# A change to a kernel

A Trainium2 kernel in raw Bass. Each change is traced through the code before it is run; then its result is given, and at the end why.

## The inputs

From the reference program:

~~~python
D_MODEL = 1024
BATCH = 1
SEQ = 512
DEPTH = 2
DEC_BATCH = 8
DEC_SEQ = 8
PAST_LEN = 2048
PAGE_SIZE = 128
HEAD_DIM = 64
MIX_WIDTH = 3 * D_MODEL // 4
MEM_WIDTH = D_MODEL - MIX_WIDTH
MEM_HEADS = MEM_WIDTH // HEAD_DIM
N_MEM = 256
N_HEADS = MIX_WIDTH // HEAD_DIM
KV_HEADS = 4
GROUP = N_HEADS // KV_HEADS
KV_WIDTH = KV_HEADS * HEAD_DIM
CONV_WIDTH = 3
CMP_BLOCK = 32
CMP_STRIDE = 16
SEL_BLOCK = 64
N_SEL = 16
WINDOW = 512
ROT_DIM = HEAD_DIM // 4
ROPE_THETA = 500000.0
NORM_EPS = 1e-6
FORCE_BONUS = 1e4
Q_BLOCK = 64
N_CONV_LAYERS = (DEPTH + 1) // 2
N_NSA_LAYERS = DEPTH // 2
CONV_SPLITS = (MEM_WIDTH, MEM_WIDTH, MIX_WIDTH, MIX_WIDTH, MIX_WIDTH, MIX_WIDTH)
NSA_SPLITS = (MEM_WIDTH, MEM_WIDTH, MIX_WIDTH) + (KV_WIDTH,) * 6 + (3 * N_HEADS, MIX_WIDTH)
CONV_IN = sum(CONV_SPLITS)
NSA_IN = sum(NSA_SPLITS)
kernel_name = 'hybrid_shortconv_nsa_memory_decoder_step'
_drawn_inputs = setup_inputs
def setup_inputs(seed: int = 0) -> dict:
    key = jax.random.key(seed)
    ks = jax.random.split(key, 24)
    f32 = jnp.float32
    n_pages = PAST_LEN // PAGE_SIZE
    n_used = DEC_BATCH * n_pages
    n_pool = n_used + max(1, n_used // 4)
    w_keep = min(WINDOW, PAST_LEN)
    def nrm(k, shape, s=1.0):
        return s * jax.random.normal(k, shape, f32)
    page_table = jax.random.permutation(ks[6], n_pool)[:n_used].reshape(DEC_BATCH, n_pages).astype(jnp.int32)
    return {
        'x_prompt': nrm(ks[0], (BATCH, SEQ, D_MODEL)),
        'x_sample': nrm(ks[1], (DEC_BATCH, DEC_SEQ, D_MODEL)),
        'mem_prompt': nrm(ks[2], (BATCH, N_MEM, D_MODEL)),
        'cache_mem_kv': nrm(ks[3], (DEPTH, DEC_BATCH, N_MEM, 2, MEM_HEADS, HEAD_DIM)),
        'cache_cmp_kv': nrm(ks[4], (N_NSA_LAYERS, n_pool, PAGE_SIZE, 2, KV_HEADS, HEAD_DIM)),
        'cache_sel_kv': nrm(ks[5], (N_NSA_LAYERS, n_pool, PAGE_SIZE, 2, KV_HEADS, HEAD_DIM)),
        'page_table': page_table,
        'state_conv': nrm(ks[7], (N_CONV_LAYERS, DEC_BATCH, CONV_WIDTH - 1, MIX_WIDTH)),
        'state_win_kv': nrm(ks[8], (N_NSA_LAYERS, DEC_BATCH, w_keep, 2, KV_HEADS, HEAD_DIM)),
        'norm_g': 1.0 + nrm(ks[9], (DEPTH, D_MODEL), 0.1),
        'final_norm_g': 1.0 + nrm(ks[10], (D_MODEL,), 0.1),
        'mem_norm_g': 1.0 + nrm(ks[11], (DEPTH, D_MODEL), 0.1),
        'w_mem_kv': nrm(ks[12], (DEPTH, D_MODEL, 2 * MEM_WIDTH), D_MODEL ** -0.5),
        'w_in_conv': nrm(ks[13], (N_CONV_LAYERS, D_MODEL, CONV_IN), D_MODEL ** -0.5),
        'conv_w': nrm(ks[14], (N_CONV_LAYERS, CONV_WIDTH, MIX_WIDTH), CONV_WIDTH ** -0.5),
        'w_in_nsa': nrm(ks[15], (N_NSA_LAYERS, D_MODEL, NSA_IN), D_MODEL ** -0.5),
        'cmp_pos_w': (CMP_BLOCK ** -0.5) * (1.0 + nrm(ks[16], (N_NSA_LAYERS, 2, CMP_BLOCK, HEAD_DIM), 0.2)),
        'cmp_phi': nrm(ks[17], (N_NSA_LAYERS, 2, HEAD_DIM, HEAD_DIM), HEAD_DIM ** -0.5),
        'w_out': nrm(ks[18], (DEPTH, D_MODEL, D_MODEL), D_MODEL ** -0.5),
    }
def setup_inputs(seed=0):
    import zlib
    import numpy as np
    out = dict(_drawn_inputs(seed))
    spreads = {}
    factors = {'cache_sel_kv': 4.319}
    for name, (base, spread) in spreads.items():
        noise = np.random.default_rng([zlib.crc32(name.encode()), seed]).standard_normal(out[name].shape)
        drawn = base * np.exp(spread * noise) if base else spread * noise
        out[name] = jnp.asarray(drawn.astype(out[name].dtype))
    for name, factor in factors.items():
        out[name] = (out[name] * factor).astype(out[name].dtype)
    return out
~~~

## The kernel

This version passes the check below. Parts that the changes do not touch are left out, as marked.

~~~python
from contextlib import ExitStack
import numpy as np
import concourse.bass as bass
from concourse import mybir
F32 = mybir.dt.float32
I32 = mybir.dt.int32
ALU = mybir.AluOpType
ACT = mybir.ActivationFunctionType
AX = mybir.AxisListType.X
D = 1024
KD = D // 128
SEQ = 512
NB, NT = 8, 8
NS = NB * NT
PT = SEQ // 128
TT = PT + 1
TOK = TT * 128
PAST = 2048
PAGE = 128
NPG = PAST // PAGE
TILE = 4
NTL = NPG // TILE
# ... lines 23 to 35 left out
SCALE = HD ** -0.5
# ... lines 37 to 49 left out
CONV_TILES = 16
OUT0_TILES = 4
PAGE_TILES = NB * NTL
CONV_AT = {"A": (0, 3, 6, 9, 12, 15), "B": (1, 4, 7, 10, 13), "C": (2, 5, 8, 11, 14)}
SUMS_AT = {}
for _c in range(CT):
    for _k, _q in (("A", (_c, 2, 1)), ("B", (_c, 3, 6)), ("C", (_c + 1, 1, 0))):
        if _c < len(CONV_AT[_k]):
# ... lines 58 to 63 stand in the diff
NSA_TURN = {0: 4, 6: 5, 10: 6, 16: 7}
NSA_PHI = {1: 4, 7: 5, 11: 6, 17: 7}
LINKS_OF_TURN = 28
EPS = 1e-6
CONST = {}
CONST_W = 0
for _n, _w in [("ident", 128), ("causal", 128), ("cmp_add", 128), ("cmp_mul", 128), ("same_gt", 128),
               ("new_add", 120), ("win_add", 8), ("chunk", 58), ("chunk4", 226), ("cos", 40), ("sin", 40),
# ... lines 72 to 76 left out
for _n, _w in [("g_mem", 16), ("g_x", 16), ("conv_w", CT * 3), ("state", CT * 16), ("pos0", 128), ("pos1", 128),
# ... lines 78 to 89 left out
for _n, _c in enumerate(CHUNK_ORDER):
    if _c == 5:
        NSA_WORK += [(_n, "half", t, (t,)) for t in range(TT)] + [(_n, "gate", 2 + b, (2 * b, 2 * b + 1)) for b in range(2)]
    elif _c == 0:
        NSA_WORK += [(_n, "gate", b, [(0, 1), (2, 3), (4, 5), (0, 1)][b]) for b in range(4)]
    elif _c == 6:
        NSA_WORK += [(_n, "gate", b, [(0, 1), (2, 3), (4, 5), (0, 1)][b - 4]) for b in range(4, 8)]
    else:
        NSA_WORK += [(_n, "full", t, (t,)) for t in range(TT)]
# ... lines 99 to 126 left out
    def at(self, stride, plus=0):
        return self.i * (self.per * stride) + (self.n * stride + plus)
class Links:
    def __init__(self, eng, sem):
        self.eng, self.sem, self.n, self.i, self.per = eng, sem, 0, None, 0
# ... lines 132 to 144 left out
def build(nc, I, O):
    ctx = ExitStack()
    with ctx:
        def sem(name):
            return ctx.enter_context(nc.semaphore(name))
        arena = ctx.enter_context(nc.sbuf_tensor("arena", [128, ARENA], F32))
        ptab = ctx.enter_context(nc.sbuf_tensor("ptab", [1, NB * NPG], I32))
        PS = ctx.enter_context(nc.psum_tensor("PS", [128, 8, 512], F32))
# ... lines 153 to 158 left out
        X = keep(TT * D).rearrange("p (t c) -> p t c", t=TT)
        HT = keep(KD * TOK).rearrange("p (k c) -> p k c", k=KD)
# ... lines 161 to 167 left out
        Gate = shared[:, SMALL_W + CT * 18:SMALL_W + CT * 18 + TT * 36].rearrange("p (t c) -> p t c", t=TT)
# ... lines 169 to 174 left out
        def at(off, n):
            assert base + off + n <= ARENA, (base, off, n)
            return arena[:, base + off:base + off + n]
# ... lines 178 to 180 left out
        def S(name):
            a, w = SMALL[name]
            return small[:, a:a + w]
        ident = C("ident")
        W = [at(4096 * n, 4096).rearrange("p (k c) -> p k c", k=KD) for n in range(2)]
        P1 = [at(8192 + 2560 * n, 2560).rearrange("p (t c) -> p t c", t=TT) for n in range(5)]
        P1.append(at(20992, 1280).rearrange("p (t c) -> p t c", t=TT))
# ... lines 188 to 195 left out
        memT = [at(15872 + 2048 * l, 2048).rearrange("p (k c) -> p k c", k=KD) for l in range(2)]
        M = at(19968, 2048).rearrange("p (t c) -> p t c", t=2)
        H = [at(22016 + 1024 * n, 1024) for n in range(2)]
        SQ = at(24064, 1024)
# ... lines 200 to 211 left out
        def weighted(T):
            return [at((19056 if T < CONV_TILES else 13312) + 2048 * m, 2048) for m in range(2)]
        def rows_of(T):
            o = 23152 + 1024 * (T % 2) if T < CONV_TILES else (17408, 24064)[T % 2]
# ... lines 216 to 223 left out
        SP = [at(2560 * n, 2560) for n in range(3)]
# ... lines 225 to 251 left out
        HTf = arena[:, TT * D:TT * D + KD * TOK]
        rope_t = [HTf[:, 1280 + 320 * n:1600 + 320 * n] for n in range(4)]
        rs = lambda a, b: stats[:, a:b]
        const_in = sem("const_in")
        mem_in = sem("mem_in")
        x_in = sem("x_in")
        pad_zero = sem("pad_zero")
        x_zero = sem("x_zero")
        w_in = [sem(f"w_in{n}") for n in range(2)]
        wg_in = sem("wg_in")
        product = sem("product")
        squared = sem("squared")
# ... lines 264 to 269 stand in the diff
        kv_taken = sem("kv_taken")
        kt_turned = sem("kt_turned")
        kt_taken = sem("kt_taken")
        kv_out = sem("kv_out")
        chunk_taken = sem("chunk_taken")
        gates_taken = sem("gates_taken")
        cp_half = sem("cp_half")
        sel_set = sem("sel_set")
        c_copied = sem("c_copied")
# ... lines 279 to 297 left out
        out_added = sem("out_added")
# ... lines 299 to 340 left out
        def row_pos(name, s):
            return S(name)[:, HD * s:HD * s + HD].unsqueeze(1).to_broadcast([128, KVH, HD])
        def tile_view(ap):
            return ap.rearrange("p (j g d) -> p j g d", g=KVH, d=HD)
        def tile_pos(name):
            return S(name).rearrange("p (j d) -> p j d", d=HD).unsqueeze(2).to_broadcast([128, 8, KVH, HD])
# ... lines 347 to 386 left out
        Pm = [HTf[:, 2560 + 1024 * n:3584 + 1024 * n].rearrange("p (h m) -> p h m", h=4) for n in range(2)]
        PTm = [[a.rearrange("p (x c) -> p x c", x=4) for a in pair] for pair in
               ((at(20992, 2048), at(23040, 2048)), (QZ.rearrange("p g b m -> p (g b m)"), at(27648, 2048)))]
        MCk = [[HTf[:, 512 * n:512 * n + 512].rearrange("p (m c) -> p m c", m=2) for n in range(4)],
# ... lines 391 to 409 left out
        def _(sp):
# ... lines 411 to 417 left out
            sp.dma_start(X[:, 0:PT, :], I["xp"].rearrange("(t p) c -> p t c", p=128)).then_inc(x_in, 16)
            sp.dma_start(X[0:NS, PT, :], I["xs"]).then_inc(x_in, 16)
# ... lines 420 to 424 left out
            for l in range(2):
                sp.wait_ge(kv_taken, 2 * (l + 1))
                sp.dma_start(O["mem"][l].rearrange("(m p) c -> p m c", p=128), MKV[l]).then_inc(kv_out, 16)
            def load_pages(first, last):
                for T in range(first, last):
# ... lines 430 to 438 left out
            for c in range(CT):
                sp.wait_ge(product, PBASE[B_CONV + c])
                load_w(B_CONV + c + 1)
                load_pages(3 * c + 2, min(3 * c + 5, CONV_TILES + 1))
# ... lines 443 to 453 left out
            sp.wait_ge(cp_phi, CONV_TILES // NTL)
# ... lines 455 to 464 left out
            load_pages(CONV_TILES + 1, CONV_TILES + 2)
            load_pages(CONV_TILES + 2, CONV_TILES + 4)
            sp.wait_ge(product, PBASE[B_N - 1])
            load_w(B_N)
            load_pages(CONV_TILES + 4, CONV_TILES + OUT0_TILES + 2)
            sp.dma_start(O["win_s"][:, 0:WIN - NT, :], I["win"][:, NT:WIN, :]).then_inc(win_copied, 16)
            sp.dma_start(Wg.rearrange("p k c -> p (k c)"), I["wg"]).then_inc(wg_in, 16)
            for n in range(B_N + 1, B_OUT1):
                sp.wait_ge(product, PBASE[n - 1])
                load_w(n)
                first = CONV_TILES + OUT0_TILES + 2 + 4 * (n - B_N - 1)
                load_pages(first, min(first + 4, PAGE_TILES))
# ... lines 477 to 488 left out
            for s, (name, kc, ko, vc, vo) in enumerate((("cmp", 2, 256, 3, 0), ("sel", 3, 256, 4, 0), ("win", 4, 256, 5, 0))):
                for half, (c, o) in enumerate(((kc, ko), (vc, vo))):
                    sp.dma_start(O[name + "_p"][:, half * 256:half * 256 + 256].rearrange("(t p) c -> p t c", p=128),
                                 P1[c][:, 0:PT, o:o + 256]).then_inc(kv_stored, 16)
                    rows = P1[c][0:NS, PT, o:o + 256]
                    if name == "win":
                        for b in range(NB):
                            sp.dma_start(O["win_s"][b, WIN - NT:WIN, half * 256:half * 256 + 256],
                                         P1[c][NT * b:NT * b + NT, PT, o:o + 256]).then_inc(kv_stored, 16)
                    else:
                        sp.dma_start(O[name + "_s"][:, half * 256:half * 256 + 256], rows).then_inc(kv_stored, 16)
# ... lines 500 to 541 left out
            for t in range(TT):
# ... lines 543 to 547 left out
            for n in range(2):
                sp.wait_ge(y_out[n], 16 * ((TT + 1 - n) // 2))
            sp.wait_ge(state_out, 16)
            sp.wait_ge(kv_out, 32)
            sp.wait_ge(win_copied, 16)
        @block.gpsimd
        def _(pool):
# ... lines 555 to 564 left out
            pool.wait_ge(h_turned, 14)
# ... lines 566 to 570 left out
            for c in range(CT):
                if c >= 2:
                    pool.wait_ge(conv_y, c - 1)
                state = S("state")[:, 16 * c:16 * c + 16].rearrange("p (b c) -> p b c", b=NB)
# ... lines 575 to 578 left out
            pool.wait_ge(h_turned, 24)
            nc.gpsimd.memset(P1all[NS:128, 2560:].rearrange("p (n t c) -> p n t c", n=4, t=TT)[:, :, PT, :], 0.0).then_inc(pad_zero, 1)
# ... lines 581 to 587 left out
            def rope(c, h0, nh):
                v = P1[c][:, :, 64 * h0:64 * (h0 + nh)].rearrange("p t (h d) -> p t h d", h=nh)
                x1, x2 = v[:, :, :, 0:8], v[:, :, :, 8:16]
                cs, sn = [C(k).rearrange("p (t d) -> p t d", t=TT).unsqueeze(2).to_broadcast([128, TT, nh, 8])
                          for k in ("cos", "sin")]
                tmp = [r[:, 0:TT * nh * 8].rearrange("p (t h d) -> p t h d", t=TT, h=nh) for r in rope_t]
# ... lines 594 to 618 left out
            nc.gpsimd.memset(HT[:, 2:8, SEQ + NS:TOK], 0.0).then_inc(ht_zero, 1)
# ... lines 620 to 635 left out
                    quad_load(pool, t + 1, 0, range(2, 4), sa_hi)
        @block.scalar
        def _(act):
            def norm_act(tiles, first, number):
                for j, src in enumerate(tiles):
                    if number == 0:
                        act.wait_ge(mem_in, 16)
                    elif number == 1:
# ... lines 644 to 654 stand in the diff
                                     ACT.Sqrt).then_inc(root, 1)
                act.wait_ge(rstd, number + 1)
            tiles0 = [M[:, 0, :], M[:, 1, :]] + [X[:, t, :] for t in range(TT)]
            def scale_rows(first, last):
                for j in range(first, last):
# ... lines 660 to 665 stand in the diff
            scale_rows(2, 4)
            for l in range(2):
                for m in range(2):
                    act.wait_ge(product, 2 * l + m + 1)
                    nc.scalar.copy(MKV[l][:, m, :], PS[:, 2 * l + m, :]).then_inc(kv_taken, 1)
            for l in range(2):
                act.wait_ge(kt_turned, l + 1)
                nc.scalar.copy(KTm[l].rearrange("p g m -> p (g m)"), PS[:, 4 + l, :]).then_inc(kt_taken, 1)
            scale_rows(4, 7)
            for i in range(C0_BLOCKS):
                act.wait_ge(product, PBASE[B_C0] + i + 1)
                dst, g = (MQT[0], i) if i < 2 else (MGT[0], i - 2)
                scale = SCALE if i < 2 else 0.5
                nc.scalar.activation(dst[:, g, 0:384], PS[:, 2 * i, 0:384], ACT.Copy, scale=scale)
                ins = nc.scalar.activation(dst[:, g, 384:576], PS[:, 2 * i + 1, 0:192], ACT.Copy, scale=scale)
                if i >= 2:
                    nc.scalar.activation(GE0[g][:, 0:384], PS[:, 2 * i, 0:384], ACT.Tanh, scale=0.5)
                    ins = nc.scalar.activation(GE0[g][:, 384:576], PS[:, 2 * i + 1, 0:192], ACT.Tanh, scale=0.5)
                ins.then_inc(chunk_taken, 1)
            def copy_rows(b):
                for r in range(2):
                    act.wait_ge(cp_sum, 2 * b + r + 1)
                    nc.scalar.copy(CR[r], PS[:, 6 + r, :]).then_inc(cp_rows, 1)
# ... lines 689 to 696 left out
            for c in range(CT):
# ... lines 698 to 700 left out
                if c == 4:
                    copy_rows(2)
# ... lines 703 to 710 left out
                if c in (1, 5):
                    b = 0 if c == 1 else 3
                    copy_rows(b)
# ... lines 714 to 718 left out
                nc.scalar.activation(E[:, 0:384], PS[:, 3, 0:384], ACT.Tanh, scale=0.5).then_inc(z_exp, 1)
                act.wait_ge(b_used, c + 1)
                nc.scalar.activation(E[:, 384:576], PS[:, 5, 192:384], ACT.Tanh, scale=0.5).then_inc(z_exp, 1)
                if c == 2:
                    copy_rows(1)
            def mem_act(l):
# ... lines 725 to 727 left out
                else:
                    act.wait_ge(sig_done, SILUS + 1)
                    act.wait_ge(product, P_GATES + TT)
                def exps(n):
# ... lines 732 to 735 left out
                    for h in range(4):
                        nc.scalar.activation(Pm[pr][:, h, :], PS[:, 2 * pr + h % 2, 256 * (h // 2):256 * (h // 2) + 256],
                                             ACT.Exp, bias=rs(60 + 8 * pr + h, 61 + 8 * pr + h),
                                             accum_out=rs(76 + 8 * pr + h, 77 + 8 * pr + h)).then_inc(ma_p, 1)
# ... lines 740 to 749 left out
                def sample_exps(p):
# ... lines 751 to 753 left out
                    for i in range(2):
                        b = 2 * p + i
                        ins = nc.scalar.activation(SPs[l][b % 4], PS[:, 6 + i, 0:256], ACT.Exp,
                                                   bias=rs(100 + b % 4, 101 + b % 4), accum_out=rs(104 + b, 105 + b))
# ... lines 758 to 774 left out
                keys(4)
                keys(5)
                sample_exps(1)
                probs(5)
                probs(7)
                sample_exps(2)
                keys(6)
                keys(7)
                sample_probs(1)
# ... lines 784 to 793 stand in the diff
                    act.wait_ge(pad_zero, 4)
                if j >= 2:
                    act.wait_ge(sig_done, j - 1)
                nc.scalar.activation(GEz[j % 2], silu_of(j), ACT.Tanh).then_inc(sig_exp, 1)
            for e, (n, kind, i, banks) in enumerate(NSA_WORK):
                c = CHUNK_ORDER[n]
                act.wait_ge(product, PBASE[B_N] + e + 1)
                if kind == "gate":
                    dst = MQT[1][:, i, :] if c == 0 and i < 2 else silu_of(i - 2 if c == 0 else i)
                    scale = SCALE if c == 0 and i < 2 else 0.5
                    nc.scalar.activation(dst[:, 0:384], PS[:, banks[0], 0:384], ACT.Copy, scale=scale)
                    ins = nc.scalar.activation(dst[:, 384:576], PS[:, banks[1], 0:192], ACT.Copy, scale=scale)
                elif kind == "half":
# ... lines 807 to 811 left out
                elif i < PT:
# ... lines 813 to 817 left out
                if e in NSA_SUMS and NSA_SUMS[e] % NTL == NTL - 1:
                    copy_rows(NSA_SUMS[e] // NTL)
# ... lines 820 to 827 left out
            act.wait_ge(product, P_GATES + TT)
            nc.scalar.activation(Gate[:, :, :], PS[:, 5, 0:180].rearrange("p (t c) -> p t c", t=TT), ACT.Tanh,
                                 scale=0.5).then_inc(gates_taken, 1)
            mem_act(1)
            for j in range(10):
                act.wait_ge(r_turned, j + 1)
                if j < 6:
                    nc.scalar.activation(QT[:, j // 2, j % 2, :], PS[:, j % 4, :], ACT.Copy, scale=-SCALE).then_inc(r_took, 1)
# ... lines 836 to 852 left out
            def cmp_exps(r):
                act.wait_ge(pc_m, r + 1)
                nc.scalar.activation(CSP, CSP, ACT.Exp, scale=-1.0).then_inc(pc_p, 1)
# ... lines 856 to 860 left out
            def exps(u, i):
# ... lines 862 to 866 left out
                for gg in range(2):
                    S = SP[u % 3][:, 1280 * gg + o:1280 * gg + o + nk]
                    c = 4 * gg + ti
                    ins = nc.scalar.activation(S, S, ACT.Exp, bias=unit_stats(u, "max")[:, c:c + 1], scale=-1.0,
                                               accum_out=unit_stats(u, "sum")[:, c:c + 1])
# ... lines 872 to 905 left out
            def front(t, prev):
                def took(first, last):
                    for j in range(first, last):
# ... lines 909 to 919 left out
                nc.scalar.activation(SPC[t.n % 2][:, 0:NC], PS[:, 5, 0:NC], ACT.Exp, bias=rs(140, 141),
                                     accum_out=rs(141, 142)).then_inc(sa_ce, 1)
# ... lines 922 to 925 left out
            def exps_win(t):
                act.wait_ge(sa_m, t.value(2, 1, base=START.sa_m))
                nc.scalar.activation(SW[:, 0:512], PS[:, 4, :], ACT.Exp, bias=rs(151, 152), accum_out=rs(153, 154)
                                     ).then_inc(sa_p, 1)
                nc.scalar.activation(SW[:, 512:576], SW[:, 512:576], ACT.Exp, bias=rs(151, 152),
                                     accum_out=rs(154, 155)).then_inc(sa_p, 1)
            def exps_sel(t):
                act.wait_ge(sa_m, t.value(2, 2, base=START.sa_m))
                nc.scalar.activation(SM, SM, ACT.Exp, bias=rs(150, 151), accum_out=rs(152, 153)).then_inc(sa_p, 1)
            def middle(t):
                if last_turn(t):
                    exps_win(t)
                    exps_sel(t)
            def back(t, fronts):
                for j in range(0, 6, 2):
                    act.wait_ge(sa_bt, t.value(6, j + 1, base=START.sa_bt))
                    act.wait_ge(sa_used, t.value(6, j - 1, base=START.sa_used))
                    nc.scalar.copy(SPT[0], PS[:, 6, :].rearrange("p (s c) -> p s c", s=4)).then_inc(sa_ba, 1)
            sample_phase(front, middle, back)
# ... lines 945 to 951 stand in the diff
            def mm(out, lhsT, rhs, start=True, stop=True):
                return nc.tensor.matmul(out, lhsT, rhs, start=start, stop=stop, skip_group_check=True)
            def turn(out, in_):
                return nc.tensor.transpose(out, in_, ident[0:in_.shape[0], 0:in_.shape[0]])
            pe.wait_ge(const_in, 48)
            def norm_turns(first, count):
                for j in range(first, first + count):
                    pe.wait_ge(scaled, j + 1)
                    for half in range(2):
                        n = 2 * j + half
                        if n >= 4:
                            pe.wait_ge(h_taken, n - 3)
                        for k in range(4):
                            ins = turn(PS[:, n % 4, 128 * k:128 * k + 128],
# ... lines 966 to 975 stand in the diff
                    ins.then_inc(product, 1)
            for l in range(2):
                pe.wait_ge(kv_taken, 2 * (l + 1))
                for g in range(2):
                    for m in range(2):
                        ins = turn(PS[:, 4 + l, 256 * g + 128 * m:256 * g + 128 * m + 128],
                                   MKV[l][:, m, 128 * g:128 * g + 128])
                ins.then_inc(kt_turned, 1)
            def chunk(src, Wb, taken, beside=None):
                for t in range(TT):
                    if taken is not None:
                        pe.wait_ge(*taken(t))
                    for k in range(KD):
                        if t < PT:
                            ins = mm(PS[:, t, :], src[:, k, 128 * t:128 * t + 128], Wb[:, k, :], k == 0, k == KD - 1)
                        else:
                            for h in range(2):
                                ins = mm(PS[64 * h:64 * h + 64, t, 0:256], src[:, k, SEQ:SEQ + NS],
# ... lines 994 to 997 left out
            norm_turns(2, TT)
            pe.wait_ge(h_taken, 14)
            pe.wait_ge(w_in[0], 32)
            pe.wait_ge(kt_taken, 2)
            for i in range(C0_BLOCKS):
                for k in range(KD):
                    mm(PS[:, 2 * i, 0:384], W[0][:, k, 128 * i:128 * i + 128], HT[:, k, 0:384], k == 0, k == KD - 1)
                    ins = mm(PS[:, 2 * i + 1, 0:192], W[0][:, k, 128 * i:128 * i + 128], HT[:, k, 384:576], k == 0,
# ... lines 1006 to 1012 left out
            def turn_blocks(rows, bank, nch):
                for s in range(4):
                    ins = turn(PS[:, bank, 128 * s:128 * s + nch], rows[0:nch, 128 * s:128 * s + 128])
                ins.then_inc(cp_turned, 1)
            def phi(BL, bank, nch):
                for g in range(2):
                    mm(PS[:, bank, 128 * g:128 * g + nch], S("phi_k"), BL[:, g, 0:nch])
                for g in range(2):
                    ins = mm(PS[0:nch, bank, 256 + 128 * g:384 + 128 * g], BL[:, 2 + g, 0:nch], S("phi_v"))
                ins.then_inc(cp_phi, 1)
            def page_sums(T):
                if T % 2 == 0:
                    return
                b, r = T // NTL, T // 2 % 2
# ... lines 1027 to 1030 left out
                o = 8 * TILE * (NTL - 1)
# ... lines 1032 to 1053 left out
            for c in range(CT):
                w = (B_CONV + c) % 2
                pe.wait_ge(w_in[w], w_count(B_CONV + c))
                for q in range(4):
                    if c:
# ... lines 1059 to 1061 left out
                        elif q == 2:
# ... lines 1063 to 1065 left out
                    for k in range(KD):
                        Wk = W[w][:, k, 128 * q:128 * q + 128]
                        mm(PS[:, q, 0:384], Wk, HT[:, k, 0:384], k == 0, k == KD - 1)
                        ins = mm(PS[:, 4 + q // 2, o:o + 192], Wk, HT[:, k, 384:576], k == 0, k == KD - 1)
# ... lines 1070 to 1072 left out
            def mem_pe(l):
# ... lines 1074 to 1086 left out
                def prob_turns(i):
# ... lines 1088 to 1090 left out
                    for hh in range(2):
                        for m in range(2):
                            c = 128 * (2 * hh + m)
                            ins = turn(PS[:, mem_bank("p", i), c:c + 128], Pm[n % 2][:, 2 * g + hh, 128 * m:128 * m + 128])
# ... lines 1095 to 1105 left out
                def key_turns(b):
                    pe.wait_ge(ms_in[b % 4], 32 * l + 16 * (b // 4 + 1))
                    bank_free("k", b)
                    for g in range(2):
                        for m in range(2):
                            c = 256 * g + 128 * m
                            ins = turn(PS[:, mem_bank("k", b), c:c + 128], MCk[l][b % 4][:, m, 128 * g:128 * g + 128])
# ... lines 1113 to 1126 left out
                def sample_turns(p):
                    pe.wait_ge(ms_p, NB // 2 * l + p + 1)
                    bank_free("s", p)
                    for i in range(2):
                        for m in range(2):
                            c = 128 * (2 * i + m)
                            ins = turn(PS[:, mem_bank("s", p), c:c + 128], SPs[l][(2 * p + i) % 4][:, 128 * m:128 * m + 128])
# ... lines 1134 to 1174 left out
                sample_values(0)
                sample_scores(3)
                sample_values(1)
                sample_turns(2)
                sample_values(2)
                sample_turns(3)
                sample_values(3)
                pe.wait_ge(ms_n, l + 1)
# ... lines 1183 to 1193 stand in the diff
                          beside if l == 0 else None)
            pe.wait_ge(conv_y, CT)
            pe.wait_ge(cp_took, CONV_TILES // NTL)
            mem_pe(0)
            pe.wait_ge(pad_zero, 3)
# ... lines 1199 to 1210 stand in the diff
                if earlier >= 0:
                    pe.wait_ge(chunk_taken, C0_BLOCKS + earlier + 1)
                for b in banks:
                    last_in[b] = e
                for k in range(KD):
                    first, last = k == 0, k == KD - 1
                    if kind == "gate":
                        o = 128 * i if CHUNK_ORDER[n] == 0 else 256 + 128 * (i - 2) if i < 4 else 128 * (i - 4)
                        mm(PS[:, banks[0], 0:384], W[w][:, k, o:o + 128], HT[:, k, 0:384], first, last)
                        ins = mm(PS[:, banks[1], 0:192], W[w][:, k, o:o + 128], HT[:, k, 384:576], first, last)
                    else:
                        wide = 512 if kind == "full" else 256
                        if i < PT:
                            ins = mm(PS[:, i, 0:wide], HT[:, k, 128 * i:128 * i + 128], W[w][:, k, 0:wide], first, last)
                        else:
                            for h in range(2):
# ... lines 1227 to 1232 stand in the diff
                for k in range(KD):
                    ins = mm(PS[:, 5, 36 * j:36 * j + 36], HT[:, k, 128 * j:128 * j + 128], Wg[:, k, :], k == 0, k == KD - 1)
                ins.then_inc(product, 1)
            pe.wait_ge(chunk_taken, C0_BLOCKS + len(NSA_WORK))
            pe.wait_ge(gates_taken, 1)
            mem_pe(1)
            pe.wait_ge(roped, 4)
            pe.wait_ge(ma_done, 4)
            pe.wait_ge(ms_done, 2)
            for j in range(10):
                if j >= 4:
                    pe.wait_ge(r_took, j - 3)
                for t in range(PT):
                    if j < 6:
                        r, g = j // 2, j % 2
                        src = P1[1 + r // 2][:, t, 256 * (r % 2) + 128 * g:256 * (r % 2) + 128 * g + 128]
                    else:
                        src = P1[3 + (j - 6) // 2][:, t, 256 + 128 * (j % 2):384 + 128 * (j % 2)]
                    ins = turn(PS[:, j % 4, 128 * t:128 * t + 128], src)
                ins.then_inc(r_turned, 1)
            for j in range(6):
                r, g = j // 2, j % 2
                src = P1[1 + r // 2][0:NS, PT, 256 * (r % 2) + 128 * g:256 * (r % 2) + 128 * g + 128]
                ins = turn(PS[:, 6, 64 * j:64 * j + 64], src)
            ins.then_inc(r_turned, 1)
            for j in range(4):
                src = P1[3 + j // 2][0:NS, PT, 256 + 128 * (j % 2):384 + 128 * (j % 2)]
                ins = turn(PS[:, 7, 64 * j:64 * j + 64], src)
            ins.then_inc(r_turned, 1)
            pe.wait_ge(r_took, 10)
            for p in range(PT):
                pe.wait_ge(cp_ra, NB * NTL + p + 1)
                pe.wait_ge(cp_rb, NB * NTL + p + 1)
# ... lines 1266 to 1275 left out
            def cmp_scores(r):
                bank = p_turn("cmp_scores", r)
                for ti in range(PT):
                    for gp in range(2):
                        ins = mm(PS[:, bank, 128 * ti + 64 * gp:128 * ti + 64 * gp + 64], QT[:, r, gp, 128 * ti:128 * ti + 128],
                                 KCp[:, gp, :])
                ins.then_inc(pc_s, 1)
            def cmp_turns(r):
                pe.wait_ge(pc_n, r + 1)
                bank = p_turn("cmp_turns", r)
                for ti in range(PT):
                    ins = turn(PS[:, bank, 128 * ti:128 * ti + 128], CSP[:, 128 * ti:128 * ti + 128])
# ... lines 1288 to 1301 left out
            def turns(u, b):
                g = BANKS_OF_P * u + b
                pe.wait_ge(pa_n, 2 * u + (1 if b in (0, 2) else 2))
                bank = p_turn("turns", g)
                for gg, ti, j, c in p_blocks(b):
                    o = 1280 * gg + KEY_TILES[1][ti] + 128 * j
                    ins = turn(PS[:, bank, c:c + 128], SP[u % 3][:, o:o + 128])
# ... lines 1309 to 1356 left out
            def front(t, prev):
                n, number = t.n % 2, t.at(1)
                pe.wait_ge(sa_ba, t.value(3, -3, base=START.sa_ba))
                pe.wait_ge(sa_bd, t.value(3, -3, base=START.sa_bd))
                for j in range(10):
                    if j >= 2:
                        pe.wait_ge(sa_fa if FRONT[j - 2] == "A" else sa_fd, front_value(t, j - 2))
                    if j < 8:
                        if j % 2 == 0:
                            places = 2 if j else 3
                            pe.wait_ge(sa_lo[j // 2][number % places], 32 * (number // places + 1))
                            pe.wait_ge(sa_hi[j // 2][number % places], 32 * (number // places + 1))
                        for q in range(2):
                            for g in range(2):
                                ins = turn(PS[:, 6 + j % 2, 256 * q + 128 * g:256 * q + 128 * g + 128],
                                           skv(number, j // 2)[:, 2 * (j % 2) + q, 128 * g:128 * g + 128])
                    else:
                        if j == 8:
                            pe.wait_ge(sa_w[number % 3], 16 * (number // 3 + 1))
                        for p in range(4):
                            ins = turn(PS[:, 6 + j % 2, 128 * p:128 * p + 128], SWI[number % 3][:, p, 128 * (j - 8):128 * (j - 7)])
                    ins.then_inc(sa_ft, 1)
                    if j == 1:
                        pe.wait_ge(sa_new, t.value(1, 0))
                        for g in range(2):
                            ins = mm(PS[:, 5, 0:NC], QZ[:, g, number, :],
# ... lines 1383 to 1387 left out
            def out_turn(number):
                pe.wait_ge(sa_mix, number)
                turn(PS[0:HD, 1, 0:128], SO).then_inc(sa_y, 1)
            def middle(t):
                number = t.at(1)
# ... lines 1393 to 1397 left out
                def four(lower, upper):
                    for gp in range(2):
                        for o, parts in ((0, lower), (1, upper)):
                            g, p = 2 * gp + o, 64 * o
                            for bank, c, w, K in parts:
                                ins = mm(PS[32 * g:32 * g + 32, bank, c:c + w],
                                         QZ[p:p + 64, gp, number, 32 * g:32 * g + 32], K(p, gp))
# ... lines 1405 to 1408 left out
                def part(c):
                    return [(c, 0, 512, lambda p, gp: skv(number, c)[p:p + 64, :, 128 * gp:128 * gp + 128])]
# ... lines 1411 to 1413 left out
                if number:
# ... lines 1415 to 1418 left out
            def back(t, fronts):
                n, number = t.n % 2, t.at(1)
                sel, win, cmp = PS[:, 0, 0:HD], PS[:, 1, HD:2 * HD], PS[:, 1, 0:HD]
                tiles = [(SPC[n][:, 0:NC], VC[0:NC, bass.ds(t.at(1), 1), :].rearrange("p a c -> p (a c)"), cmp, True, True)]
                tiles += [(SW[:, 128 * j:128 * j + 128], SWI[number % 3][:, j, 256:512], win, j == 0, j == 3) for j in range(4)]
                tiles.insert(2, (SW[:, 512:576], Vn[0:NS, 1, :], win, False, False))
                late = tiles[4:]
                tiles[4:] = [(SM[:, 128 * j:128 * j + 128], skv(number, j // 4)[:, j % 4, 256:512], sel, j == 0, False)
                             for j in range(NPG)]
                tiles += [(SM[:, 2048:2112], Vn[0:NS, 0, :], sel, False, True)] + late
                def turns(j):
# ... lines 1430 to 1432 left out
                    for q, (p, _, _, _, _) in enumerate(tiles[4 * j:4 * j + 4]):
                        ins = turn(PS[0:p.shape[1], 6 + j % 2, 128 * q:128 * q + 128], p)
# ... lines 1435 to 1438 left out
                for j in range(6):
# ... lines 1440 to 1442 left out
                    for q, (p, v, out, first, last) in enumerate(tiles[4 * j:4 * j + 4]):
                        for g in range(KVH):
                            ins = mm(out[32 * g:32 * g + 32], SPT[j % 2][0:p.shape[1], q, 32 * g:32 * g + 32],
                                     v[:, HD * g:HD * g + HD], first, last)
# ... lines 1447 to 1454 left out
            out_proj(HT, B_OUT1, 1)
        @block.vector
        def _(dve):
            lk = Links(dve, dve_links)
            tt, tcopy, ts = nc.vector.tensor_tensor, nc.vector.tensor_copy, nc.vector.tensor_scalar
            bc = lambda ap, n: ap.unsqueeze(len(ap.shape)).to_broadcast(list(ap.shape) + [n])
            def norm_dve(first, count, number):
                a, b = 20 + first, 20 + first + count
                dve.wait_ge(squared, first + count)
                ts(rs(a, b), rs(first, first + count), 1.0 / D, EPS, ALU.mult, ALU.add).then_inc(mean_sq, 1)
                dve.wait_ge(root, number + 1)
                nc.vector.reciprocal(rs(a, b), rs(a, b)).then_inc(rstd, 1)
# ... lines 1467 to 1480 stand in the diff
                    for m in range(2):
                        p = 64 * tp + 32 * m
                        first = 64 * r + 32 * tp - m
# ... lines 1484 to 1492 stand in the diff
            def page_tile(T):
                made, rows = weighted(T), rows_of(T)
                dve.wait_ge(cp_in[T % 2], 16 * TILE * (T // 2 + 1))
                if T:
                    dve.wait_ge(cp_ra, T)
                    dve.wait_ge(cp_rb, T)
                tt(tile_view(made[0]), tile_view(PG[T % 2]), tile_pos("tile_pos0"), ALU.mult).then_inc(cp_a, 1)
                tt(tile_view(made[1]), tile_view(PG[T % 2]), tile_pos("tile_pos1"), ALU.mult).then_inc(cp_b, 1)
# ... lines 1501 to 1517 left out
            for c in range(CT):
                Up, Us = U[c % 2][:, 0:514], U[c % 2][:, 514:594].rearrange("p (b c) -> p b c", b=NB)
                wj = lambda j: S("conv_w")[:, 3 * c + j:3 * c + j + 1]
# ... lines 1521 to 1562 left out
            def mem_dve(l, YT):
                if l == 0:
                    dve.wait_ge(conv_y, CT)
                    dve.wait_ge(cp_phi, CONV_TILES // NTL)
                else:
                    dve.wait_ge(product, P_GATES + TT)
# ... lines 1569 to 1624 left out
                lk.link(nc.vector.reciprocal(rs(104, 112), rs(104, 112)))
                dve.wait_ge(ms_o, NB // 2 * (l + 1))
                tt(SOm[l], PS[:, 2, :].rearrange("p (b d) -> p b d", b=NB), bc(rs(104, 112), HD), ALU.mult).then_inc(ms_n, 1)
                dve.wait_ge(ms_y, l + 1)
                for h in range(4):
                    o, g = 64 * (h % 2), h // 2
                    ins = tt(YT[o:o + 64, g, SEQ:SEQ + NS].rearrange("p (b t) -> p b t", b=NB),
                             PS[0:HD, 4:6, :].rearrange("p k (b x) -> p (k b) x", b=4)[:, :, 32 * h:32 * h + NT],
# ... lines 1633 to 1638 stand in the diff
                        if l == 0 and (n, t) in OUT0_MADE:
                            page_tile(OUT0_MADE[n, t])
                        dve.wait_ge(product, PBASE[first + n] + t + 1)
                        if t < PT:
                            xs = X[:, t, 512 * n:512 * n + 512]
                            tt(xs, xs, PS[:, t, :], ALU.add).then_inc(out_added, 1)
                        else:
                            for h in range(2):
                                xs = X[0:NS, t, 512 * n + 256 * h:512 * n + 256 * h + 256]
                                ins = tt(xs, xs, PS[NS * h:NS * h + NS, t, 0:256], ALU.add)
# ... lines 1649 to 1659 stand in the diff
                if t >= 2:
                    dve.wait_ge(y_out[t % 2], 16 * (t // 2))
# ... lines 1662 to 1670 stand in the diff
                dve.wait_ge(sig_exp, j + 1)
                stt(silu_of(j), GEz[j % 2], 1.0, silu_of(j), ALU.add, ALU.mult).then_inc(sig_done, 1)
            dve.wait_ge(gates_taken, 1)
            ts(Gate, Gate, 0.5, 0.5, ALU.mult, ALU.add).then_inc(sig_done, 1)
            mem_dve(1, HT)
            dve.wait_ge(qz_zero, 2)
            dve.wait_ge(r_turned, 11)
            for g in range(KVH):
# ... lines 1679 to 1702 left out
            def cmp_shift(r):
# ... lines 1704 to 1709 left out
                tt(each(CSP), each(CSP), bc(low, 32), ALU.subtract).then_inc(pc_m, 1)
            def cmp_norm(r):
# ... lines 1712 to 1718 left out
                tt(each(CSP), each(CSP), bc(w, 32), ALU.mult).then_inc(pc_n, 1)
# ... lines 1720 to 1733 left out
            def norm(u):
# ... lines 1735 to 1744 left out
                for gg in range(2):
                    for ti in range(PT):
                        o = 1280 * gg + KEY_TILES[1][ti]
                        S = SP[u % 3][:, o:o + 128 * (ti + 1)]
                        ins = ts(S, S, w[:, 4 * gg + ti:4 * gg + ti + 1], None, ALU.mult)
                    ins.then_inc(pa_n, 1)
            def mix(p):
                dve.wait_ge(pa_v, 2 * (p + 1))
                tt(HT[:, 2 + p, 0:SEQ], PS[:, 6, :], ZT[:, p, 0:SEQ], ALU.mult).then_inc(pa_mix, 1)
# ... lines 1754 to 1809 left out
            def masks(t, cmp_max):
# ... lines 1811 to 1823 left out
                for c in (2, 3, 0, 1):
# ... lines 1825 to 1827 left out
                    elif c == 0:
                        dve.wait_ge(sa_s, t.value(1, 1, base=START.sa_s))
                        step_dve(381)
                    lk.did(ttr(SM[:, 512 * c:512 * c + 512].rearrange("p (n k) -> p n k", k=SB),
                               PS[:, c, :].rearrange("p (n k) -> p n k", k=SB), bc(SMB[:, 8 * c:8 * c + 8], SB), 1.0, -3e38,
# ... lines 1833 to 1840 left out
            def back(t, fronts):
# ... lines 1842 to 1863 left out
                for g in range(KVH):
                    o, gp = 64 * (g % 2), g // 2
                    ins = tcopy(HT[o:o + 64, 2 + gp:7 + gp:2, bass.ds(t.at(NT, SEQ), NT)],
# ... lines 1867 to 1877 left out
            tt(HT[:, 2:8, SEQ:SEQ + NS], HT[:, 2:8, SEQ:SEQ + NS], ZT[:, :, SEQ:SEQ + NS], ALU.mult).then_inc(sz_done, 1)
# ... lines 1879 to 1888 left out
def constants():
# ... lines 1890 to 1907 left out
    put("chunk4", p[:, None] // 4 + 8 * TILE * (NTL - 1) == np.arange(226)[None, :])
    pos = (p[:, None] + 128 * np.arange(TT)[None, :]).astype(np.float32)
# ... lines 1910 to 1918 left out
def lay_out(x):
# ... lines 1920 to 1941 left out
    parts = {
        "g_mem": f["mem_norm_g"].reshape(2, KD, 128).transpose(2, 0, 1).reshape(128, 16),
        "g_x": f["norm_g"].reshape(2, KD, 128).transpose(2, 0, 1).reshape(128, 16),
# ... lines 1945 to 1967 left out
    I = {k[3:]: nc.dram_tensor(k, v.shape, I32 if v.dtype == np.int32 else F32, kind="ExternalInput").ap()
         for k, v in arrays.items()}
# ... lines 1970 to 1981 left out
~~~

## The check

Each version is built for the chip and then run in the instruction-level simulator with its race detector on. The run must end, and the outputs must be finite and agree with the reference within bounds. A version can fail by a data race, a semaphore race, a deadlock, NaN or inf, wrong values, a read of memory that it has not written, or a refusal by the build. The simulator fills memory that was never written with NaN and refuses most reads of bytes that still belong to an earlier tile. The race detector takes semaphore waits and drains, with what follows from them, as order. Queue order serves between TensorE's matmuls and transposes, except in the row-tile case below; on another engine it does not order a compute instruction's write after an earlier compute instruction's read, whatever the distance. It also counts as data races, when nothing orders them, two engines on one PSUM bank and 32-partition quadrant, reads included; two matmuls from different row tiles of one tiling mode into one bank and quadrant; and two Pool instructions in which different Q7 cores both read or both write the same 16 partitions, the cores being counted from each operand's start partition. A wait on an engine's compute instruction covers its earlier compute instructions. Most reads of SBUF or PSUM bytes last written under another tensor's name are refused, padding included.

## Change 1, to the kernel above

~~~diff
--- before.py
+++ after.py
@@ -58,6 +58,8 @@
             SUMS_AT[_q] = CONV_AT[_k][_c]
 TURN_AT = {(1, 3, 0): 0, (3, 0, 4): 1, (4, 1, 6): 2, (5, 3, 0): 3}
 PHI_AT = {(1, 3, 7): 0, (3, 1, 2): 1, (4, 2, 3): 2, (5, 3, 7): 3}
+TURN_BANK = {14: 0, 15: 1, 16: 2, 17: 5, 18: 3, 19: 5, 20: 2, 21: 5, 22: 4, 23: 5}
+NEXT_TURNS = {0: 9, 1: 10, 3: 11}
 OUT0_SUMS = {(0, 2): 16, (0, 4): 17, (1, 2): 18, (1, 3): 19}
 OUT0_MADE = {(0, 0): 16, (0, 2): 17, (1, 0): 18, (1, 2): 19}
 NSA_SUMS = {1: 20, 2: 21, 3: 22, 5: 23, 6: 24, 7: 25, 8: 26, 9: 27, 10: 28, 12: 29, 14: 30, 15: 31}
@@ -264,6 +266,7 @@
         mean_sq = sem("mean_sq")
         root = sem("root")
         rstd = sem("rstd")
+        root_ready = sem("root_cell_set")
         scaled = sem("scaled")
         h_turned = sem("h_turned")
         h_taken = sem("h_taken")
@@ -644,11 +647,7 @@
                         act.wait_ge(x_in, 32)
                         if j == PT:
                             act.wait_ge(x_zero, 1)
-                    elif number == 2:
-                        if j == TT - 1:
-                            copy_rows(CONV_TILES // NTL)
-                        act.wait_ge(out_added, TT + j + 1)
-                    nc.scalar.activation(HTf[:, 0:1024] if number == 2 else SQ, src, ACT.Square, accum_out=rs(first + j, first + j + 1)).then_inc(squared, 1)
+                    nc.scalar.activation(SQ, src, ACT.Square, accum_out=rs(first + j, first + j + 1)).then_inc(squared, 1)
                     act.wait_ge(squared, first + j + 1)
                 act.wait_ge(mean_sq, number + 1)
                 nc.scalar.activation(rs(20 + first, 20 + first + len(tiles)), rs(20 + first, 20 + first + len(tiles)),
@@ -660,6 +659,8 @@
                     if j >= 2:
                         act.wait_ge(h_turned, 2 * (j - 1))
                     nc.scalar.activation(H[j % 2], tiles0[j], ACT.Copy, scale=rs(20 + j, 21 + j)).then_inc(scaled, 1)
+            act.wait_ge(root_ready, 1)
+            nc.scalar.activation(rs(383, 384), rs(383, 384), ACT.Sqrt)
             norm_act(tiles0[0:2], 0, 0)
             scale_rows(0, 2)
             norm_act(tiles0[2:7], 2, 1)
@@ -784,10 +785,23 @@
                 sample_exps(3)
                 sample_probs(3)
             mem_act(0)
-            norm_act([X[:, t, :] for t in range(TT)], 7, 2)
-            for j in range(TT):
-                act.wait_ge(h_turned, 2 * (7 + j - 1))
-                nc.scalar.activation(H[(7 + j) % 2], X[:, j, :], ACT.Copy, scale=rs(27 + j, 28 + j)).then_inc(scaled, 1)
+            act.wait_ge(kv_out, 32)
+            def root_of(t):
+                act.wait_ge(out_added, TT + t + 1)
+                nc.scalar.activation(at(27648, 1024), X[:, t, :], ACT.Square, accum_out=rs(7 + t, 8 + t)).then_inc(squared, 1)
+                act.wait_ge(mean_sq, 3 + t)
+                nc.scalar.activation(rs(27 + t, 28 + t), rs(27 + t, 28 + t), ACT.Sqrt).then_inc(root, 1)
+                act.wait_ge(rstd, 3 + t)
+                if t == TT - 1:
+                    act.wait_ge(squared, 12)
+            def scaled_tile(t):
+                act.wait_ge(h_turned, 2 * (7 + t - 1))
+                nc.scalar.activation(H[(7 + t) % 2], X[:, t, :], ACT.Copy, scale=rs(27 + t, 28 + t)).then_inc(scaled, 1)
+            for t in range(TT):
+                if t == TT - 1:
+                    copy_rows(CONV_TILES // NTL)
+                root_of(t)
+                scaled_tile(t)
             def silu(j):
                 if j == 0:
                     act.wait_ge(cp_took, NB)
@@ -945,7 +959,7 @@
             for j in range(TT):
                 act.wait_ge(out_added, 3 * TT + j + 1)
                 nc.scalar.activation(SQ, X[:, j, :], ACT.Square, accum_out=rs(12 + j, 13 + j)).then_inc(squared, 1)
-                act.wait_ge(mean_sq, 3 + j + 1)
+                act.wait_ge(mean_sq, 7 + j + 1)
                 nc.scalar.activation(rs(32 + j, 33 + j), rs(32 + j, 33 + j), ACT.Sqrt).then_inc(root, 1)
         @block.tensor
         def _(pe):
@@ -966,10 +980,11 @@
                                        H[j % 2][:, 512 * half + 128 * k:512 * half + 128 * k + 128])
                         ins.then_inc(h_turned, 1)
             norm_turns(0, 2)
-            pe.wait_ge(h_taken, 4)
             for l in range(2):
                 pe.wait_ge(w_in[l], 16)
                 for m in range(2):
+                    if l == 0:
+                        pe.wait_ge(h_taken, 2 * (m + 1))
                     for k in range(KD):
                         ins = mm(PS[:, 2 * l + m, :], memT[l][:, k, 128 * m:128 * m + 128], W[l][:, k, :],
                                  k == 0, k == KD - 1)
@@ -1183,11 +1198,25 @@
                 for b in range(NB):
                     ins = turn(PS[0:HD, 4 + b // 4, 128 * (b % 4):128 * (b % 4) + 128], SOm[l][:, b, :])
                 ins.then_inc(ms_y, 1)
+            def tile_turns(j):
+                pe.wait_ge(scaled, j + 1)
+                pe.wait_ge(out_added, TT + {7: 2, 8: 3, 9: 4, 10: 4, 11: 5}[j])
+                for half in range(2):
+                    n = 2 * j + half
+                    earlier = [m for m in TURN_BANK if m < n and TURN_BANK[m] == TURN_BANK[n]]
+                    if earlier:
+                        pe.wait_ge(h_taken, earlier[-1] + 1)
+                    for k in range(4):
+                        ins = turn(PS[:, TURN_BANK[n], 128 * k:128 * k + 128],
+                                   H[j % 2][:, 512 * half + 128 * k:512 * half + 128 * k + 128])
+                    ins.then_inc(h_turned, 1)
             def out_proj(YT, first, l):
                 for n in range(2):
                     def beside(j):
                         if (n, j) in OUT0_SUMS:
                             page_sums(OUT0_SUMS[n, j])
+                        if n and j in (2, 3):
+                            tile_turns(5 + j)
                     pe.wait_ge(w_in[(first + n) % 2], w_count(first + n))
                     chunk(YT, W[(first + n) % 2],
                           lambda t, n=n: (out_added, 2 * TT * l + t + 1 if n else 2 * TT * l),
@@ -1199,12 +1228,12 @@
             pe.wait_ge(ma_done, 2)
             pe.wait_ge(ms_done, 1)
             out_proj(YT0, B_OUT0, 0)
-            pe.wait_ge(out_added, 2 * TT)
-            norm_turns(7, TT)
-            pe.wait_ge(h_taken, 2 * 12)
             last_in = {}
+            tile_turns(9)
             for e, (n, kind, i, banks) in enumerate(NSA_WORK):
                 w = (B_N + n) % 2
+                if n == 0:
+                    pe.wait_ge(h_taken, 21 if i == 2 else 16 + 2 * i)
                 if e == 0 or NSA_WORK[e - 1][0] != n:
                     pe.wait_ge(w_in[w], w_count(B_N + n))
                 earlier = max(last_in.get(b, -1) for b in banks)
@@ -1227,6 +1256,8 @@
                                 ins = mm(PS[64 * h:64 * h + 64, i, 0:wide // 2], HT[:, k, SEQ:SEQ + NS],
                                          W[w][:, k, wide // 2 * h:wide // 2 * (h + 1)], first, last)
                 ins.then_inc(product, 1)
+                if e in NEXT_TURNS:
+                    tile_turns(NEXT_TURNS[e])
                 page_work(e, NSA_SUMS, NSA_TURN, NSA_PHI)
             pe.wait_ge(wg_in, 16)
             for j in range(TT):
@@ -1467,14 +1498,19 @@
             def take_h(j, outs):
                 for half in range(2):
                     n = 2 * j + half
+                    bank = TURN_BANK.get(n, n % 4)
                     dve.wait_ge(h_turned, n + 1)
                     for dst, g in outs:
                         ins = tt(dst[:, 4 * half:4 * half + 4, :],
-                                 PS[:, n % 4, :].rearrange("p (k c) -> p k c", k=4), bc(g[:, 4 * half:4 * half + 4], 128),
+                                 PS[:, bank, :].rearrange("p (k c) -> p k c", k=4), bc(g[:, 4 * half:4 * half + 4], 128),
                                  ALU.mult)
                     ins.then_inc(h_taken, 1)
+            nc.vector.memset(rs(383, 384), 1.0).then_inc(root_ready, 1)
             nc.vector.memset(X[NS:128, PT, :], 0.0).then_inc(x_zero, 1)
+            norm_dve(0, 2, 0)
             dve.wait_ge(const_in, 48)
+            for j in range(2):
+                take_h(j, [(memT[l][:, :, 128 * j:128 * j + 128], S("g_mem")[:, 8 * l:8 * l + 8]) for l in range(2)])
             lk.link(nc.vector.memset(at(25856, 256), 0.0))
             for r in range(2):
                 for tp in range(2):
@@ -1484,9 +1520,6 @@
                         skip = 1 if first < 0 else 0
                         ins = tcopy(SEL[r][p:p + 32, first + skip:first + 32], ident[p:p + 32, p + skip:p + 32])
             ins.then_inc(sel_set, 1)
-            norm_dve(0, 2, 0)
-            for j in range(2):
-                take_h(j, [(memT[l][:, :, 128 * j:128 * j + 128], S("g_mem")[:, 8 * l:8 * l + 8]) for l in range(2)])
             norm_dve(2, TT, 1)
             for j in range(2, 7):
                 take_h(j, [(HT[:, :, 128 * (j - 2):128 * (j - 1)], S("g_x")[:, 0:8])])
@@ -1633,6 +1666,8 @@
                              MGT[l][o:o + 64, g, SEQ:SEQ + NS].rearrange("p (b t) -> p b t", b=NB), ALU.mult)
                 ins.then_inc(ms_done, 1)
                 dve.wait_ge(ms_done, l + 1)
+            def take_next(j):
+                take_h(j, [(HT[:, :, 128 * (j - 7):128 * (j - 6)], S("g_x")[:, 8:16])])
             def add_out(first, l):
                 for n in range(2):
                     for t in range(TT):
@@ -1649,11 +1684,17 @@
                             ins.then_inc(out_added, 1)
                         if (l, n) == (1, 1):
                             finish(t)
+                        if (l, n) == (0, 1):
+                            if t == 2:
+                                take_next(7)
+                            norm_dve(7 + t, 1, 2 + t)
+                            if t == 3:
+                                take_next(8)
             def finish(t):
                 q = rs(32 + t, 33 + t)
                 dve.wait_ge(squared, 12 + t + 1)
                 ts(q, rs(12 + t, 13 + t), 1.0 / D, EPS, ALU.mult, ALU.add).then_inc(mean_sq, 1)
-                dve.wait_ge(root, 3 + t + 1)
+                dve.wait_ge(root, 7 + t + 1)
                 lk.link(nc.vector.reciprocal(q, q))
                 if t == 0:
                     dve.wait_ge(gfin_in, 16)
@@ -1662,9 +1703,8 @@
                 nc.vector.scalar_tensor_tensor(fin[t % 2], X[:, t, :], q, gfin, ALU.mult, ALU.mult).then_inc(y_ready, 1)
             mem_dve(0, YT0)
             add_out(B_OUT0, 0)
-            norm_dve(7, TT, 2)
-            for j in range(TT):
-                take_h(7 + j, [(HT[:, :, 128 * j:128 * j + 128], S("g_x")[:, 8:16])])
+            for j in (9, 10, 11):
+                take_next(j)
             for T in range(CONV_TILES + OUT0_TILES, PAGE_TILES):
                 page_tile(T)
             for j in range(SILUS):
~~~

### Trace

1. The hunks in order.
- Constants: `TURN_BANK` maps half-tile turns 14 to 23 onto PSUM banks 0 to 5; `NEXT_TURNS` maps 0, 1, 3 to tiles 9, 10, 11.
- New semaphore `root_ready`.
- `norm_act`: the `number == 2` branch and its HT scratch go.
- ScalarE: an early `Sqrt` on `rs(383, 384)`.
- ScalarE: after `mem_act(0)`, `root_of` and `scaled_tile` per tile, with scratch `at(27648, 1024)`, a `kv_out` wait, and `copy_rows` moved.
- ScalarE, final norm: `mean_sq` base 3 becomes 7.
- TensorE: the `h_taken` wait before the memory projection is split by m.
- TensorE: `tile_turns`, called from `beside` for tiles 7 and 8.
- TensorE: `out_added`, `norm_turns(7, TT)` and `h_taken` 24 go; `tile_turns(9)` stands before the NSA loop, with new per-block `h_taken` waits.
- TensorE: `tile_turns(NEXT_TURNS[e])` inside the loop.
- VectorE: `take_h` uses the bank table; a memset of `rs(383, 384)`; the memory norm is moved ahead of SEL.
- VectorE: `take_next`, per-tile `norm_dve`, `root` base 7, takes 9 to 11 at the end.

2. Do the norm counters agree? `squared` is 2 after memory, 7 after X, then 8 to 12. `norm_dve(7 + t, 1, 2 + t)` waits `squared` 8+t, raises `mean_sq` to 3+t, and waits `root` 3+t. `root_of(t)` waits `mean_sq` 3+t and `rstd` 3+t. For t=0 that is 8, 3, 3, 3; for t=2, 10, 5, 5, 5; for t=4, 12, 7, 7, 7. The final norm therefore starts at 8, as `7 + j + 1` and `7 + t + 1` ask. These agree.

3. The warm-up Sqrt: who writes column 383 first? `nc.vector.memset(rs(383, 384), 1.0).then_inc(root_ready, 1)` does, and `act.wait_ge(root_ready, 1)` precedes the read. Closed.

4. The split memory wait. Norm turns 0 to 3 hold banks 0 to 3. With l=0, m=0 writes bank 0 using memT columns 0:128, needing tile 0's halves, so `h_taken` 2. m=1 writes bank 1 using columns 128:256, needing 4. l=1 uses banks 2 and 3 after the 4 has been seen. But m=0 needs bank 0 alone, turn 0, covered by 2. Closed.

5. The Square scratch. Can two Squares overlap on `at(27648, 1024)`? Between them ScalarE waits `mean_sq` 3+t, which VectorE raises after `squared` 8+t. That orders them. `kv_out` 32 shows that the MKV stores have finished; some of the other buffers that lie there are in left-out lines. X tile t is read after `out_added` TT+t+1, the second half's addition, so both halves are in.

6. H reuse. `scaled_tile(t)` waits `h_turned` 2*(6+t). For t=0 that is 12, for t=2 it is 16, for t=4 it is 20. The previous owner of `H[(7 + t) % 2]` is tile 5+t, whose turns end at 2*(6+t), if each tile is turned exactly once. That condition has to be tested on the TensorE side.

7. Tiles 7 and 8 beside the output projection. At n=1, j=2: `tile_turns(7)` waits `scaled` 8 and `out_added` 7, writing banks 0 and 1. `out_added` 7 shows that VectorE has read chunk banks 0 and 1 of n=1. At j=3: `tile_turns(8)` waits `scaled` 9 and `out_added` 8, writing banks 2 and 5. Bank 2 is covered; bank 5 was last read for `ms_done`, which TensorE awaited. Can this stall? Tile 7 needs ScalarE's `root_of(0)`, which needs VectorE's addition and norm at t=0; neither needs tile 7. `take_next(7)` stands after addition t=2 and waits `h_turned` 16. No cycle appears. `h_turned` is 18 after tile 8.

8. After the projection: `tile_turns(9)` stands before the loop. It waits `scaled` 10 and `out_added` 9, turns half 18 into bank 3, then half 19 into bank 5 after `h_taken` 18. It reads `H[1]`. `h_turned` becomes 20. Then e=0 runs: it waits `h_taken` 16+2i (or 21 when i is 2) and its weights. After its matmuls comes `if e in NEXT_TURNS: tile_turns(NEXT_TURNS[e])`.

9. What is `NEXT_TURNS[0]`? The table reads `{0: 9, 1: 10, 3: 11}`, so e=0 calls `tile_turns(9)` a second time. Is there a line that makes one of the calls empty? `tile_turns` has no guard; both issue eight transposes and two increments. Second call: `scaled` 10 and `out_added` 9 already hold. Half 18: `earlier` for bank 3 is empty, since no key below 18 maps to 3. No `h_taken` wait is issued, and bank 3 is written again. Half 19: `earlier` is [17], wait 18, already met, and bank 5 is written again. `h_turned` runs to 22 where the consumers expect 20.

10. Who reads bank 3 meanwhile? `take_next(9)` on VectorE waits `h_turned` 19, the first call, and reads `PS[:, 3, :]`, raising `h_taken` to 19. Is the second write ordered after that read? It would need `h_taken` 19 on TensorE between the two calls. In the printed code the NSA wait for i=0 is 16, and for i=1 it is 18. The chunk order is left out; if the first block has i=0, as the table's e=0, 1, 3 placement with banks implies, the wait is 16. `w_in` comes from a DMA behind `product`, not behind `h_taken`. VectorE reaches `take_next(9)` only after `norm_dve(11, 1, 6)`, so it is commonly still pending. Nothing orders VectorE's read of bank 3 against TensorE's second write. The Trainium skill's PSUM page says that two engines on one bank and quadrant at once collide and the hardware does not arbitrate. Bank 5 has the same exposure through half 19.

11. Step 6's condition now fails as well. `scaled_tile(4)` waits `h_turned` 20, which the first `tile_turns(9)` meets, and overwrites `H[1]`. The second call reads `H[1]` with no order against that write; its `scaled` 10 wait is about the earlier fill.

12. The surplus also shifts later waits. `take_next(10)` waits `h_turned` 21 and 22; the second tile 9 meets both, so VectorE may read banks 2 and 5 before tile 10 is turned. `take_next(11)` waits 23 and 24, which the tile 10 turns meet; bank 4 may be read before tile 11's turn. HT could then hold wrong columns. All waits are at-least waits, so the surplus itself blocks nobody. `h_taken` still reaches 24 at the end.

13. Weighing. The counters, the scratch and the beside turns hold on the printed lines. The repeated `tile_turns(9)` is unconditional and leaves three unordered pairs: bank 3 and bank 5 between TensorE and VectorE, and `H[1]` between ScalarE and TensorE. Wrong values in HT would follow, but a race detector meets the unordered accesses first. A deadlock is not indicated. The forecast is a data race.

Verdict before the run: it fails with a data race (chance of passing: 4 in 100).

### Result

The version failed with a data race.

~~~text
PsumBankConflict: PSUM bank conflict (core 0): DVE READ(PS) and the earlier PE WRITE(PS) both use PSUM bank 3, partitions 0-31, and nothing orders them: the earlier instruction is PE instruction #972 and engine DVE is only synchronized with PE instructions through #956.
Prior Instruction I-6305 :  PE Matmult out=[dt.float32@PS_set+1920:[[4096, 128], [1, 128]]] in=[dt.float32@arena_set+14592:[[53080, 128], [1, 128]], dt.float32@arena_set+44454:[[53080, 128], [1, 128]]] start_tensor_calc=True stop_tensor_calc=True is_transpose=True tile_size=(128, 128) tile_position=(0, 0)  update:S[h_turned]++1
Current Instruction I-10573 : DVE TensorTensor wait:S[h_turned]>=19 out=[dt.float32@arena_set+5376:[[53080, 128], [640, 4], [1, 128]]] in=[dt.float32@PS_set+1536:[[4096, 128], [1, 512]], dt.float32@arena_set+15782:[[53080, 128], [1, 4], [0, 128]]] op=AluOpType.mult  update:S[h_taken]++1
~~~

## Trying a fix

Steps 9 and 10: DVE's read of bank 3 at `h_turned` 19 meets the second `tile_turns(9)`'s write, PE #972, beyond the synchronized #956. Each tile needs one call. Tile 9 stays before the loop; the table entries move up, so tile 11 precedes `page_sums(21)`.

~~~diff
--- before.py
+++ after.py
@@ -60,5 +60,5 @@
 PHI_AT = {(1, 3, 7): 0, (3, 1, 2): 1, (4, 2, 3): 2, (5, 3, 7): 3}
 TURN_BANK = {14: 0, 15: 1, 16: 2, 17: 5, 18: 3, 19: 5, 20: 2, 21: 5, 22: 4, 23: 5}
-NEXT_TURNS = {0: 9, 1: 10, 3: 11}
+NEXT_TURNS = {0: 10, 1: 11}
 OUT0_SUMS = {(0, 2): 16, (0, 4): 17, (1, 2): 18, (1, 3): 19}
 OUT0_MADE = {(0, 0): 16, (0, 2): 17, (1, 0): 18, (1, 2): 19}
~~~

Tiles 9, 10 and 11 are turned once, so `h_turned` ends at 24 and each bank reuse has its `h_taken` wait. Keeping tile 11 at e=3 would likely deadlock: `page_sums(21)` at e=2 needs a `page_tile` that VectorE makes after `take_next(11)`. Tile 11 at e=1 needs `scaled` 12, reachable after tile 9. Left-out banks of `page_work` and the scratch at 27648 remain the risk, which seems small. Chance of passing: 85 in 100.

The patched version passed the check.

The run confirms that one call of `tile_turns` per tile clears the bank 3 race; it did not run on a chip. The patch cures the fault and gives up the change's places for tiles 10 and 11, now after blocks 0 and 1. The forecast's "each bank reuse has its `h_taken` wait" is false: halves 18 and 22 rest on `out_added`. Its deadlock guessed at left-out lines and was not run.

## Why change 1 failed

The deciding rule, from the message and the Trainium skill's page on PSUM (Partial Sum Buffer), is that two engines on one bank and quadrant need an order, reads included. Before the change `norm_turns(7, TT)` turned each tile once, and from half 4 on waited `h_taken` n - 3 before it wrote a bank again.

A chip can be harmed: that page gives `PSUM_COLLISION` and wrong read data when the accesses overlap. The surplus counts also let tiles 10 and 11 be taken early.

The trace in hindsight. Steps 8 to 10 decided it: the repeated call, no guard, and no wait for bank 3. The result settles the bank 3 pair.

Step 12's counts are right, since in the failing version tile 10 raises `h_turned` to 24. Step 13's "three unordered pairs" is too few: by step 12, VectorE's early reads of banks 2 and 5 are unordered with the turns of tile 10 too.

Step 10 rested on the left-out chunk order for its wait of 16, and step 5 left the scratch's other users open. The second exposures, bank 5, `H[1]` and the shifted counts, were not reported; the patched version has none of them, since tile 9 is turned once.

To carry over. When a table of deferred calls is added beside a direct call of the same unguarded function, list every call by its argument and check that each tile is issued once and that the semaphore's total matches what the consumers count.
